# A change to a kernel

A Trainium2 kernel in raw Bass. Each change is traced through the code before it is run; then its result is given, and at the end why.

## The inputs

From the reference program:

~~~python
D_MODEL = 2048
BATCH = 1
SEQ = 256
DEPTH = 1
DEC_BATCH = 8
DEC_SEQ = 4
PAST_LEN = 1024
PAGE_SIZE = 128
MIX_WIDTH = D_MODEL
A_WIDTH = MIX_WIDTH // 2
A_GROUPS = 8
A_CH = A_WIDTH // A_GROUPS
A_CHUNK = 128
B_WIDTH = MIX_WIDTH - A_WIDTH
B_HEADS = 8
B_HEAD_DIM = B_WIDTH // B_HEADS
B_KV_HEADS = 2
B_GQA = B_HEADS // B_KV_HEADS
IDX_HEADS = 16
IDX_DIM = 64
TOPK_MAX = 256
Q_BLOCK = 128
REL_BUCKETS = 32
REL_MAX_DIST = 128
MEM_LEN = 256
MEM_HEADS = 4
MEM_HEAD_DIM = 128
MEM_WIDTH = MEM_HEADS * MEM_HEAD_DIM
N_GROUPS = 4
EXPERTS_PER_GROUP = 4
N_EXPERTS = N_GROUPS * EXPERTS_PER_GROUP
TOP_K_IN_GROUP = 2
EXPERT_FF = 512
EPS = 1e-6
IN_SIZES = (A_WIDTH, A_WIDTH, B_HEADS * B_HEAD_DIM, B_KV_HEADS * B_HEAD_DIM, B_KV_HEADS * B_HEAD_DIM, IDX_HEADS * IDX_DIM, IDX_DIM, IDX_HEADS)
IN_COLS = 2 * A_WIDTH + B_HEADS * B_HEAD_DIM + 2 * B_KV_HEADS * B_HEAD_DIM + IDX_HEADS * IDX_DIM + IDX_DIM + IDX_HEADS
kernel_name = 'hymba_gmlp_dsa_hmoe_decode_step'
~~~

The reference program's inputs, by name, type and shape:

~~~text
x_prompt: float32 [1, 256, 2048]
x_sample: float32 [8, 4, 2048]
cache_k: float32 [1, 80, 128, 2, 128]
cache_v: float32 [1, 80, 128, 2, 128]
cache_idx_k: float32 [1, 80, 128, 64]
cache_mem_k: float32 [1, 8, 256, 4, 128]
cache_mem_v: float32 [1, 8, 256, 4, 128]
page_table: int32 [8, 8]
mem_prompt: float32 [1, 256, 2048]
norm_mix: float32 [1, 2048]
w_in: float32 [1, 2048, 4688]
a_vnorm: float32 [1, 8, 128]
a_ws: float32 [1, 8, 128, 128]
a_b: float32 [1, 8, 128]
b_qnorm: float32 [1, 128]
b_knorm: float32 [1, 128]
rel_bias: float32 [32, 8]
w_out: float32 [1, 2048, 2048]
norm_mem: float32 [1, 2048]
mem_wq: float32 [1, 2048, 512]
mem_wk: float32 [1, 2048, 512]
mem_wv: float32 [1, 2048, 512]
mem_qnorm: float32 [1, 128]
mem_knorm: float32 [1, 128]
mem_wo: float32 [1, 512, 2048]
norm_ffn: float32 [1, 2048]
w_group: float32 [1, 2048, 4]
b_group: float32 [1, 4]
w_router: float32 [1, 2048, 16]
b_router: float32 [1, 16]
w_gate: float32 [1, 16, 2048, 512]
w_up: float32 [1, 16, 2048, 512]
w_down: float32 [1, 16, 512, 2048]
~~~

## The kernel

This version passes the check below. Parts that the changes do not touch are left out, as marked.

~~~python
import numpy as np
import concourse.bass as bass
from concourse import mybir
from contextlib import ExitStack
F32 = mybir.dt.float32
I32 = mybir.dt.int32
U32 = mybir.dt.uint32
ALU = mybir.AluOpType
ACT = mybir.ActivationFunctionType
AX = mybir.AxisListType
D = 2048
T = 256
NB, NS = 8, 4
R = NB * NS
NT = T + R
KT = D // 128
# ... lines 17 to 23 left out
CAP = 64
# ... lines 25 to 33 left out
NBLK = NBK + NOVF
# ... lines 35 to 38 left out
ROWS = (128, 128, R)
# ... lines 40 to 55 left out
def shape_constants():
    c = np.zeros((128, NCONST + NT), np.float32)
    def put(name, a):
        at, w = CONST_COLS[name]
        c[:a.shape[0], at:at + w] = a
# ... lines 61 to 94 left out
def decode_step(nc, consts, buckets, x_prompt, x_sample, cache_k, cache_v, cache_idx_k, cache_mem_k,
# ... lines 96 to 100 left out
    with ctx:
# ... lines 102 to 109 left out
        MSLOT = 4096
        ring = sb("ring", 6 * MSLOT)
        def slot(i):
            return ring[:, (i % NSLOT) * SLOT:(i % NSLOT + 1) * SLOT].rearrange("p (k n) -> p k n", k=4)
        cursor = [NSLOT * SLOT]
        def early(w):
            at = cursor[0]
            cursor[0] += w
            assert cursor[0] <= 6 * MSLOT
            return ring[:, at:at + w]
# ... lines 120 to 134 left out
        X = sb("X", 6144)
        hx = X[:, :].rearrange("p (t d) -> p t d", t=3)
# ... lines 137 to 140 left out
        NC = sb("NC", 2 * KT * NT)
        nT_ = NC[:, 0:KT * NT]
# ... lines 143 to 145 left out
        C_ = NC[:, KT * NT:2 * KT * NT]
        mixT = C_[:, :].rearrange("p (k t) -> p k t", k=KT)
        memT = C_[:, 0:4096].rearrange("p (k t) -> p k t", k=KT)
        XNN = sb("XNN", 4400 + 2048)
        XN = XNN[:, 0:4400]
# ... lines 151 to 153 left out
        hT2 = XNN[:, 0:KT * NT].rearrange("p (k t) -> p k t", k=KT)
        nT2 = mixT
        sq_sum, sq_tmp = XNN[:, 4608:4608 + NT], XNN[:, 4896:4896 + NT]
# ... lines 157 to 159 left out
        NAT = XNN[:, 4400:6448]
# ... lines 161 to 165 left out
        nine = sb("nine", MSLOT)
# ... lines 167 to 183 left out
        def cc(name, rows=128):
            at, w = CONST_COLS[name]
            return cst[0:rows, at:at + w]
        ident = cc("ident")
        PS = ctx.enter_context(nc.psum_tensor("PS", [128, 8, 512], F32))
        toep = dram("toep", [8, 128, 385])
        nsc = dram("nsc", [NT, D])
        xts = dram("xts", [128, KT * NT])
        sems = {}
        def S(name):
            if name not in sems:
                sems[name] = ctx.enter_context(nc.semaphore(name))
            return sems[name]
# ... lines 197 to 204 left out
        ITEM_OF = {(k, c): n for n, (k, c, _) in enumerate(ITEMS)}
        NITEM = len(ITEMS)
        N_OUT, N_MQ = ITEM_OF["out", 0], ITEM_OF["mq", 0]
# ... lines 208 to 290 left out
        PSF = PS[:, :, :].rearrange("p b n -> p (b n)")
        mvv = mv[:, :].rearrange("p (t c) -> p t c", t=2)
        mkTv = mkT[:, :].rearrange("p (h k) -> p h k", h=4)
        mqTv = mqT.rearrange("p (h t) -> p h t", h=4)
        SQv = SQ[:, :].rearrange("p (u k) -> p u k", u=4)
        UB = XN[:, 0:1024].rearrange("p (u k) -> p u k", u=4)
        PTU = XN[:, 3584:4096].rearrange("p (u c k) -> p u c k", u=2, c=2)
        PTU_m = X[:, 5632:6144].rearrange("p (u c k) -> p u c k", u=2, c=2)
        def mem_raw(b):
            return stageM[:, 1024 * b:1024 * b + 1024] if b < 4 else ring[:, 5 * MSLOT + 1024 * (b - 4):5 * MSLOT + 1024 * (b - 3)]
        def mem_keys(b):
            x = XN[:, 1024 * b:1024 * b + 1024] if b < 4 else C_[:, 1024 * (b - 4):1024 * (b - 3)] if b < 6 else \
                XNN[:, 5424:6448] if b == 6 else X[:, 4608:5632]
            return x.rearrange("p (h k) -> p h k", h=4)
        def mem_values(b):
            return mem_raw(b).rearrange("p (r c) -> p r c", r=2)
        PBm = XN[:, 0:256]
        PTm = XN[:, 256:512].rearrange("p (r k) -> p r k", r=2)
        m_rows = XN[:, 1024:2048]
# ... lines 310 to 318 stand in the diff
        NL = len(LOTS)
        def lot_of(wv, e, part):
            return wv[e, :, part * MSLOT:(part + 1) * MSLOT] if wv is down_v else wv[e, :, part, :]
        xg = nT_[:, 0:D].rearrange("p (b d) -> p b d", b=2)
        XT = C_[:, 1536:2560].rearrange("p (i h r) -> p i h r", i=8, h=2)
        XT2 = mkT[:, 0:1024].rearrange("p (i h r) -> p i h r", i=8, h=2)
        gain_x = gcol[:, 48:64].rearrange("p (h i) -> p i h", h=2).unsqueeze(3).broadcast_to([128, 8, 2, CAP])
        sg, hid = C_[:, 2560:3072], C_[:, 3072:3584]
        hT = C_[:, 3584:3840].rearrange("p (f r) -> p f r", f=4)
        hTs = C_[:, 4416:4416 + 4 * STRIP].rearrange("p (f r) -> p f r", f=4)
        sg_star, hid_star = SQ[:, 0:256], SQ[:, 256:512]
        ysb = XN[:, 0:2048].rearrange("p (b x) -> p b x", b=2)
        tabS = sb("tabS", NBLK, U32)
        tabF = small[:, 256:256 + 3 * NBLK]
        rnk, s32, l32, later = (small[:, 352 + 16 * i:368 + 16 * i] for i in range(4))
        strips = small[:, 416:424].rearrange("p (s b) -> p s b", s=2)
# ... lines 335 to 350 left out
        def rows_of(b):
            return XT2 if b == BSTAR + 1 else XT
# ... lines 353 to 358 left out
        hot0, rank0, passed0 = natS[:, 64:256].rearrange("p (t r) -> p t r", t=3), natS[:, 24:27], natS[:, 28:31]
# ... lines 360 to 364 left out
        NLOT = NEXP * NL
        HELD = [(NLOT - 2 + i) % NRING for i in range(2)]
        SPARE = [i for i in range(NRING) if i not in HELD][:NL]
        FREED = NLOT + NRING - 2
# ... lines 369 to 410 left out
        def _(sp):
            for t in range(2):
                sp.dma_start(hx[:, t, :], x_prompt[0, t * 128:(t + 1) * 128, :]).then_inc(S(f"x_in{t}"), 16)
            sp.dma_start(hx[0:R, 2, :], x_sample.rearrange("b s d -> (b s) d")).then_inc(S("x_in2"), 16)
            n = 0
            for kind, c, wv in ITEMS + [("wo", c, wo_v[:, :, c * 512:(c + 1) * 512]) for c in range(4)]:
                if (kind, c) == ("out", 2):
                    rw = routeW.rearrange("p (k n) -> p k n", k=KT)
                    sp.wait_ge(S("routew_zero"), 1)
                    for cols, w in ((rw[:, :, 0:4], w_group), (rw[:, :, 4:20], w_router)):
                        sp.dma_start(cols, w[0].rearrange("(k p) n -> p k n", p=128)).then_inc(S("routew_in"), 16)
                    for cols, b in ((routeB[:, 0:4], b_group), (routeB[:, 4:20], b_router)):
                        sp.dma_start(cols, bass.AP(b.tensor, 0, [[0, 128], [1, b.shape[1]]])).then_inc(S("routew_in"), 16)
                if n == 0:
                    sp.dma_start(W80, wv).then_inc(S("w80_in"), 16)
                    n = 4
                    continue
                for q in range(4 if kind != "wo" else 1):
                    if n >= 2 * NSLOT:
                        sp.wait_ge(S("ring_free"), n - NSLOT + 1)
                    sp.dma_start(slot(n)[:, :, 0:wv.shape[2]], wv[:, 4 * q:4 * q + 4, :])\
                        .then_inc(S(f"ring_in{n % NSLOT}"), 16)
                    n += 1
                    if n == 9:
                        sp.wait_ge(S("x_laid_v"), 4)
                        sp.wait_ge(S("x_laid_a"), 8)
                        sp.dma_start(xts, C_).then_inc(S("xT_saved"), 16)
                        for t in range(2):
                            sp.dma_start(memX[:, t, :], mem_prompt[0, t * 128:(t + 1) * 128, :]).then_inc(S(f"mem_in{t}"), 16)
            sp.wait_ge(S("stored_in6"), 16 * 5)
            for e in range(NEXP):
                expert = e
                if e == NFIXED:
                    sp.wait_ge(S("hot_ready"), 3)
                if e >= NFIXED:
# ... lines 446 to 451 stand in the diff
                    sp.dma_start(ring_at[lot % NRING], lot_of(wv, expert, part)).then_inc(S(f"moe_in{lot % NRING}"), 16)
            sp.wait_ge(S("route_ready"), 1)
            nov = sp.value_load(ids_nov, min_val=0, max_val=NOVF)
            sp.wait_ge(S("moe_free"), FREED)
            with sp.Fori(0, NOVF) as b:
                with sp.If(b < nov):
                    e = sp.value_load(ids[0:1, bass.ds(b + 91, 1)], min_val=0, max_val=NEXP - 1)
                    for i, (wv, part) in enumerate(LOTS):
                        sp.wait_ge(S("moe_free"), b * NL + (FREED - NL + i + 1))
                        sp.dma_start(ring_at[SPARE[i]], lot_of(wv, e, part)).then_inc(S(f"moe_in{SPARE[i]}"), 16)
            for n, (t, x) in enumerate(LAST):
                sp.wait_ge(S("y_ready"), n + 1)
                y, row = (y_prompt, t * 128) if t < 2 else (y_sample, 0)
                sp.dma_start(bass.AP(y.tensor, row * D + 512 * x, [[D, ROWS[t]], [1024, 2], [1, 512]]),
                             hx[0:ROWS[t], t, :].rearrange("p (h x c) -> p h x c", h=2, x=2)[:, :, x, :])\
                    .then_inc(S("y_stored"), 16)
            sp.wait_ge(S("y_stored"), 16 * len(LAST))
        @block.gpsimd
        def _(pool):
# ... lines 471 to 482 left out
            for j in range(13):
                if j == 3:
                    pool.wait_ge(S("ring_free"), 4 * N_OUT)
# ... lines 486 to 489 left out
                elif j < 12:
# ... lines 491 to 512 left out
            for t in range(3):
                pool.wait_ge(S("row_out"), 4 * t + 4)
                pool.dma_start(nsc[t * 128:t * 128 + ROWS[t], :], hx[0:ROWS[t], t, :]).then_inc(S("n_out"), 16)
# ... lines 516 to 518 left out
            def block_rows(b, buf, done):
                nc.gpsimd.indirect_dma_start(xg[:, buf, :], None, nsc.rearrange("t (h d) -> (t h) d", h=2),
                                             bass.IndirectOffsetOnAxis(ap=tabS[:, b:b + 1], axis=0),
                                             bounds_check=2 * NT - 1, oob_is_err=False).then_inc(S(done), 16)
            for b in range(1, NBK):
                if b >= 2:
                    pool.wait_ge(S("xt_ready"), b - 1)
                block_rows(b, b % 2, f"xg_in{b % 2}")
            pool.wait_ge(S("route_ready"), 1)
            nov = pool.value_load(ids_nov, min_val=0, max_val=NOVF)
            for b in range(NOVF):
                with pool.If(nov > b):
                    pool.wait_ge(S("xt_ready"), NBK + b)
                    block_rows(NBK + b, 1, "ov_x")
        @block.tensor
        def _(pe):
# ... lines 535 to 538 left out
            def first_rows():
                for t in range(3):
                    pe.wait_ge(S(f"x_in{t}"), 16)
                    for q in range(4):
# ... lines 543 to 547 left out
                        for i in range(4):
                            k = 4 * q + i
                            last = tr(PS[:, g % 8, 128 * i:128 * i + ROWS[t]], hx[0:ROWS[t], t, 128 * k:128 * k + 128],
                                      ident[0:ROWS[t], 0:ROWS[t]])
# ... lines 552 to 557 left out
            def row_scales():
                pe.wait_ge(S("rs_diag"), 2)
                for t in range(3):
                    last = mm(PS[:, 6, t * 128:t * 128 + ROWS[t]], ones_row[0:ROWS[t], :],
                              rs_diag[0:ROWS[t], t * 128:t * 128 + ROWS[t]], start=True, stop=True)
# ... lines 563 to 568 left out
            def products(n):
# ... lines 570 to 576 left out
                for q in range(4):
# ... lines 578 to 580 left out
                    for k in range(4):
                        kt = 4 * q + k
                        if n == 0:
# ... lines 584 to 587 left out
                            continue
# ... lines 589 to 600 left out
                    last.then_inc(S("ring_free"), 1)
# ... lines 602 to 606 left out
            def fold(n):
# ... lines 608 to 610 left out
                if n == 0:
                    for t in range(3):
                        last = tr(bank[0:ROWS[t], width * t:width * t + width], spart[0:width, t * 128:t * 128 + ROWS[t]],
# ... lines 614 to 723 left out
            def first_keys(b):
                pe.wait_ge(S("acc_out"), N_OUT - 1)
                for c in range(2):
                    for half in range(2):
# ... lines 728 to 730 left out
                        elif g >= 2:
# ... lines 732 to 763 left out
            def memory_rows():
                for t in range(2):
                    pe.wait_ge(S(f"mem_in{t}"), 16)
                    for q in range(4):
                        bank = group()
                        for i in range(4):
                            last = tr(bank[:, 128 * i:128 * i + 128], memX[:, t, 4 * q + i:D:KT], ident)
# ... lines 771 to 875 left out
            pe.nop().then_inc(S("moe_free"), 2)
            def turned(n, q, j, lhs, src, width=4):
# ... lines 878 to 886 left out
            for c in range(4):
                for q in range(4):
                    next_slot()
                    for j in range(4):
                        if c and q == 0:
                            pe.wait_ge(S("h_add"), 4 * (c - 1) + j + 1)
                        last = turned(N_OUT + c, q, j, None, mixT)
                        if q == 3 and j < 3:
                            last.then_inc(S("h_sum"), 1)
                    last.then_inc(S("ring_free"), 1)
# ... lines 897 to 915 left out
            for q in range(4):
                next_slot()
                pe.wait_ge(S("h_laid"), 4 * q + 4)
                for h in range(4):
                    last = turned(N_MQ, q, h, None, nT)
                    if q == 3 and h < 3:
                        last.then_inc(S("q_turned"), 1)
                    if q < 3 and h == 3:
                        last.then_inc(S("ring_free"), 1)
# ... lines 925 to 938 left out
            last.then_inc(S("ring_free"), 1)
# ... lines 940 to 1009 left out
            pe.nop().then_inc(S("moe_free"), 2)
            pe.wait_ge(S("unit_o_free"), len(UNITS_M))
            pe.nop().then_inc(S("moe_free"), 1)
            pe.wait_ge(S("m_laid"), 2)
            pe.wait_ge(S("routew_in"), 64)
            def router(c):
                pe.wait_ge(S("h_laid"), KT + 4 * c + 4)
                for j in range(4):
                    kt = 4 * c + j
                    last = mm(PS[32 * j:32 * j + 32, 6, 0:NT], routeW[:, 32 * kt:32 * kt + 32], nT2[:, kt, :],
                              start=c == 0, stop=c == 3)
                return last
            for c in range(4):
                next_slot()
                for j in range(4):
                    if c:
                        pe.wait_ge(S("h_add"), KT + 4 * (c - 1) + j + 1)
                    last = turned(N_MQ + 1 + c, 0, j, None, moT, 1)
                    if j < 3:
                        last.then_inc(S("h_sum"), 1)
                    if c and j == 1:
# ... lines 1031 to 1036 stand in the diff
            for t in range(3):
                for sq in (sq_sum, sq_tmp):
                    last = mm(PS[0:ROWS[t], 7, t:t + 1], sq[:, t * 128:t * 128 + ROWS[t]], cc("ones")[:, 0:1],
                              start=sq is sq_sum, stop=sq is sq_tmp)
            last.then_inc(S("h_sums"), 1)
            pe.wait_ge(S("r_sums_sb"), 1)
            for t in range(3):
                last = mm(PS[0:ROWS[t], 4, 20 * t:20 * t + 20], logitT[:, t * 128:t * 128 + ROWS[t]], cc("fold")[:, 0:20],
                          start=True, stop=True)
            last.then_inc(S("r_ready"), 1)
            def turn_rows(t):
                for q in range(4):
                    g = 4 * t + q
                    if g >= 4:
                        pe.wait_ge(S("row_out"), g - 3)
                    for i in range(4):
                        last = tr(PS[0:ROWS[t], q, 128 * i:128 * i + 128], hT2[:, 4 * q + i, t * 128:t * 128 + ROWS[t]], ident)
# ... lines 1054 to 1063 stand in the diff
            def slot_table(bank, a, z):
                for half in range(2):
                    for n in range(6):
                        rows = ROWS[n % 3]
                        last = mm(PS[64 * half:64 * half + 64, bank, 0:z - a], row_hot[0:rows, n, :], blk_tab[0:rows, n, a:z],
                                  start=n == 0, stop=n == 5)
                return last
            def keep_clock(n):
                for i in range(n):
# ... lines 1073 to 1085 stand in the diff
                    put = tr if i else mm
                    last = put(PS[:, i // 4, (i % 4) * 128:(i % 4) * 128 + 128], xg[:, k, i:D // 2:8], ident)
                return last
            def combine(k, s, banks):
                for half in range(2):
                    rows = slice(64 * half, 64 * half + 64)
                    if s < 4:
                        t, x = s // 2, s % 2
                        last = mm(PS[:, banks + half, :], slot_w[rows, k, 128 * t:128 * t + 128],
                                  ysb[rows, k, 512 * x:512 * x + 512], start=True, stop=True)
                    else:
                        for x in range(2):
                            last = mm(PS[32 * x:32 * x + 32, banks + half, :], slot_w[rows, k, T:NT],
                                      ysb[rows, k, 512 * x:512 * x + 512], start=True, stop=True)
                return last
            def combine_step(k, s):
                if s == 0:
                    if k < NFULL - 1:
                        pe.wait_ge(S("y_out_psum"), k + 1)
                    elif k == BSTAR:
# ... lines 1106 to 1113 left out
                    pe.wait_ge(S("y_out_psum"), b + (NFULL + 1))
                pe.wait_ge(S("comb_free"), b * NCOMB_OV + (NCOMB_IN + s))
                for half in range(2):
                    rows = slice(64 * half, 64 * half + 64)
                    last = mm(PS[:, 6 + half, :], slot_w[rows, 0, TOKENS[s // 2]:TOKENS[s // 2] + 128],
                              ysb[rows, 0, 512 * (s % 2):512 * (s % 2) + 512], start=True, stop=True)
                last.then_inc(S("comb"), 1)
            def lots_of(landed, g):
                return [landed(2 * g + half).rearrange("p (k n) -> p k n", k=8) for half in range(2)]
            def full_products(x, weights, kt):
                for half in range(2):
                    last = mm(PS[64 * half:64 * half + 64, 2, :], x[:, kt % 8, kt // 8, :], weights[half][:, kt % 8, :],
                              start=kt == 0, stop=kt == KT - 1)
                    yield last
            def strip_products(x, sub, bank, weights, kt):
                for c in range(4):
# ... lines 1130 to 1137 stand in the diff
                        weights = lots_of(landed, kt // 8)
# ... lines 1139 to 1144 stand in the diff
                    for kt in range(8 * g, 8 * g + 8):
                        if kt % 3 == 2:
                            between(kt // 3)
                        for last in full_products(XT, weights, kt):
                            pass
                    for kt in range(8 * g, 8 * g + 8):
                        for c, last in enumerate(strip_products(XT2, 0, 3, weights, kt)):
                            if kt % 8 == 7 and c % 2:
                                last.then_inc(S("moe_free"), 1)
            def light_gate_up(x, sub, landed, between):
                for kt in range(KT):
                    if kt % 3 == 2:
                        between(kt // 3)
                    if kt % 8 == 0:
                        weights = lots_of(landed, kt // 8)
                    for c, last in enumerate(strip_products(x, sub, 2, weights, kt)):
                        if kt % 8 == 7 and c % 2:
                            last.then_inc(S("moe_free"), 1)
# ... lines 1163 to 1174 left out
            def last_combine(t, x, banks):
                for half in range(2):
                    rows = slice(64 * half, 64 * half + 64)
                    last = mm(PS[0:ROWS[t], banks + half, :], slot_w[rows, (NBK - 1) % 2, t * 128:t * 128 + ROWS[t]],
# ... lines 1179 to 1191 left out
            def down(landed, bank=4, between=lambda: None):
                for q in range(2):
                    if q:
                        between()
                    w = landed(4 + q).rearrange("p (f n) -> p f n", f=2)
                    for f in range(2 * q, 2 * q + 2):
                        last = down_products(bank, w, f)
                    last.then_inc(S("moe_free"), 1)
            def star_down(landed):
                for q in range(2):
                    w = landed(4 + q).rearrange("p (f n) -> p f n", f=2)
                    for f in range(2 * q, 2 * q + 2):
                        down_products(4, w, f)
                    for f in range(2 * q, 2 * q + 2):
                        last = strip_down(1, w, f)
                    last.then_inc(S("moe_free"), 1)
            def light_down(bank, landed, done):
                for q in range(2):
                    w = landed(4 + q).rearrange("p (f n) -> p f n", f=2)
                    for f in range(2 * q, 2 * q + 2):
                        last = strip_down(bank, w, f)
                    done(last, q)
# ... lines 1214 to 1231 stand in the diff
                    slot_table(7, 0, 3 * NBLK).then_inc(S("route_sum"), 1)
            def gap(p):
                if p == 0:
                    return tables
                return lambda s: combine_step(COMBINED_IN[p], s) if p in COMBINED_IN and s < 4 else None
            for p in range(NEXP):
                b, sub = block_of(p), sub_of(p)
                if p == PSTAR:
                    pe.wait_ge(S("xt_laid"), BSTAR + 2)
                    star_gate_up(lots_at(p), gap(p))
                    pe.wait_ge(S("hidden"), PSTAR + 1)
                    hidden_t(2).then_inc(S("ht_ready"), 1)
                    combine_step(COMBINED_IN[p], 4)
                    pe.wait_ge(S("hidden"), PSTAR + 2)
                    strip_hidden_t(hid_star).then_inc(S("ht_ready"), 1)
# ... lines 1247 to 1255 stand in the diff
                    hidden_t().then_inc(S("ht_ready"), 1)
                    if p:
                        combine_step(p - 1, 4)
                    pe.wait_ge(S("ht_laid"), p + 1)
                    if p:
                        pe.wait_ge(S("y_out_psum"), p)
                    down(lots_at(p), between=(lambda: None) if p else (lambda: block_rows_t(1)))
                    continue
                light_gate_up(rows_of(b), sub, lots_at(p), gap(p))
                if sub and b + 1 < NBK:
                    pe.wait_ge(S("y_strips"), strips_before(p))
                    block_rows_t(b + 1)
                pe.wait_ge(S("hidden"), hidden_of(p))
                strip_hidden_t(hid).then_inc(S("ht_ready"), 1)
                if b + 1 == BSTAR and sub:
                    block_rows_t(BSTAR + 1)
                if p in COMBINED_IN:
                    combine_step(COMBINED_IN[p], 4)
                if p == NEXP - 1:
                    pe.wait_ge(S("route_ready"), 1)
                    pe.wait_ge(S("comb_free"), NCOMB_IN)
                    nov = pe.value_load(ids_nov, min_val=0, max_val=NOVF)
                    with pe.If(nov > 0):
                        with pe.Fori(0, NOVF) as o:
# ... lines 1280 to 1286 stand in the diff
                                pe.wait_ge(S("xt_laid"), o + (NBK + 1))
                                gate_up(landed, lambda s: None)
                                pe.wait_ge(S("hidden"), o + (NEXP + 2))
                                hidden_t(2).then_inc(S("ht_ready"), 1)
                                pe.wait_ge(S("ht_laid"), o + (NEXP + 2))
                                down(landed, 0)
                                for s in range(NCOMB_OV):
                                    combine_over(o, s)
                                pe.wait_ge(S("comb_free"), o * NCOMB_OV + (NCOMB_IN + NCOMB_OV))
                pe.wait_ge(S("ht_laid"), hidden_of(p))
                if p < NEXP - 1:
                    light_down(4 + sub, lots_at(p), lambda last, q: last.then_inc(S("moe_free"), 1))
                else:
                    light_down(4 + sub, lots_at(p), lambda last, q: last.then_inc(S("y_last"), 1))
            pe.wait_ge(S("y_strips"), 2 * (NLIGHT + 1))
            for n, (t, x) in enumerate(LAST[:4]):
# ... lines 1303 to 1311 left out
        def _(act):
# ... lines 1313 to 1320 left out
            def row_squares():
                for t in range(2):
# ... lines 1323 to 1325 left out
                    A(nT_[:, 0:D], hx[:, t, :], ACT.Square, accum_out=xss[:, t:t + 1]).then_inc(S("rowsq"), 1)
                for t in range(1, 3):
                    for q in range(4):
                        act.wait_ge(S("xr_ready"), 4 * t + q + 1)
                        rows = PS[:, (4 * t + q) % 8, :].rearrange("p (k t) -> p k t", k=4)[:, :, 0:ROWS[t]]
                        A(xT[:, 4 * q:4 * q + 4, t * 128:t * 128 + ROWS[t]], rows, ACT.Copy).then_inc(S("x_laid_a"), 1)
# ... lines 1332 to 1338 left out
            def evacuate(n):
                kind, c, _ = ITEMS[n]
                b, ps = n % 2, 3 * (n % 2)
                act.wait_ge(S("ring_free"), 4 * (n + 1))
# ... lines 1343 to 1359 left out
                elif kind == "mv":
# ... lines 1361 to 1383 left out
            def item_layout(n):
# ... lines 1385 to 1406 left out
                elif c in (4, 5):
# ... lines 1408 to 1490 left out
            act.preload_act_table(ACT.Square)
# ... lines 1492 to 1553 left out
            act.preload_act_table(ACT.Exp)
            for b in range(3, 8):
# ... lines 1556 to 1561 left out
                if b == 4:
                    act.wait_ge(S("s_max"), 1)
                    A(PB[:, 0, :], PSF[:, 0:NKEY], ACT.Exp, bias=st_neg[:, 0:1], accum_out=st_sum[:, 0:1])\
                        .then_inc(S("s_exp"), 1)
            g = 32
            for x in range(2):
                if x:
                    act.wait_ge(S("s_max"), 2)
                    A(PB[:, 1, :], PSF[:, 1536:1536 + NKEY], ACT.Exp, bias=st_neg[:, 1:2], accum_out=st_sum[:, 1:2])\
# ... lines 1571 to 1598 left out
            for h in range(4):
                if h < 3:
                    act.wait_ge(S("q_turned"), h + 1)
                else:
                    act.wait_ge(S("ring_free"), 4 * N_MQ + 4)
# ... lines 1604 to 1639 left out
                for h in range(4):
                    last = A(moT[:, h, T:NT].rearrange("p (b z q) -> p b z q", b=4, z=2)[:, :, z, :],
                             PS[:, 7 - z, 128 * h:128 * h + 128].rearrange("p (b z h q) -> p b z h q", b=4, z=2, h=4)[:, :, z, h, :],
                             ACT.Copy)
                last.then_inc(S("m_laid"), 1)
            for k in range(KT):
                act.wait_ge(S("h_add"), KT + k + 1)
                A(nT2[:, k, :], hT2[:, k, :], ACT.Copy, scale=gcol[:, 32 + k:33 + k]).then_inc(S("h_laid"), 1)
            act.wait_ge(S("r_sums"), 1)
            act.dma_start(iota_t, consts[:, NCONST:NCONST + NT]).then_inc(S("iota_in"), 16)
            A(logitT, PS[:, 6, 0:NT], ACT.Copy).then_inc(S("r_sums_sb"), 1)
            def rows_out(g):
                t, q = g // 4, g % 4
                act.wait_ge(S("row_turned"), g + 1)
                A(hx[0:ROWS[t], t, 512 * q:512 * q + 512], PS[0:ROWS[t], q, :], ACT.Copy).then_inc(S("row_out"), 1)
            for g in range(12):
# ... lines 1656 to 1664 stand in the diff
                act.wait_ge(S("moe_free"), NL * p + NRING + 4)
                A(sg[64:128, :], PS[0:64, 2, :], ACT.Silu, scale=tabF[0:64, at:at + 1]).then_inc(S("silu"), 1)
            def full_hidden(p, bank):
                act.wait_ge(S("ht_ready"), p + 1)
                A(hT, PS[:, bank, 0:256].rearrange("p (f r) -> p f r", f=4), ACT.Copy).then_inc(S("ht_laid"), 1)
            def strip_hidden(n):
                act.wait_ge(S("ht_ready"), n)
                A(hTs, PS[:, 3, 0:4 * STRIP].rearrange("p (f r) -> p f r", f=4), ACT.Copy).then_inc(S("ht_laid"), 1)
            def strip_rows(b, sub, bank):
                act.wait_ge(S("comb"), NCOMB * (b - 1))
                for x in range(2):
                    last = A(ysb[64 + STRIP * sub:64 + STRIP * sub + STRIP, b % 2, 512 * x:512 * x + 512],
                             PS[64 + 32 * x:96 + 32 * x, bank, :], ACT.Copy)
                last.then_inc(S("y_strips"), 1)
            for p in range(NEXP):
# ... lines 1680 to 1683 left out
                elif p == PSTAR:
                    full_silu(p)
                    A(sg_star[64:128, :], PS[0:64, 3, 0:256], ACT.Silu,
# ... lines 1687 to 1689 left out
                    act.wait_ge(S("moe_free"), NL * p + NRING + NL)
                    strip_rows(BSTAR + 1, 0, 1)
                else:
                    act.wait_ge(S("moe_free"), NL * p + NRING + 4)
                    A(sg[64:128, 0:256], PS[0:64, 2, 0:256], ACT.Silu,
                      scale=strips[0:64, sub, b + 1 - NFULL:b + 2 - NFULL]).then_inc(S("silu"), 1)
                    strip_hidden(hidden_of(p))
                    if p < NEXP - 1:
                        act.wait_ge(S("moe_free"), NL * p + NRING + NL)
# ... lines 1699 to 1701 left out
            with act.Fori(0, NOVF) as b:
                with act.If(b < nov):
                    act.wait_ge(S("moe_free"), b * NL + (FREED + 4))
                    act.wait_ge(S("ov_rs"), b + 1)
                    A(sg[64:128, :], PS[0:64, 2, :], ACT.Silu, scale=over_rs[0:64, :]).then_inc(S("silu"), 1)
# ... lines 1707 to 1713 left out
        def _(dve):
# ... lines 1715 to 1727 left out
            def first_rows():
# ... lines 1729 to 1736 left out
                own(STT(nT_[0:R, D:2 * D], hx[0:R, 2, :], 1.0, hx[0:R, 2, :], ALU.mult, ALU.mult, accum_out=xss[0:R, 2:3]))
# ... lines 1738 to 1741 left out
                rsqrt(xrs, rx, xss, 1.0 / D, rt)
                for t in range(3):
                    last = TS(rs_diag[0:ROWS[t], t * 128:t * 128 + ROWS[t]], ident[0:ROWS[t], 0:ROWS[t]], xrs[0:ROWS[t], t:t + 1],
# ... lines 1745 to 1764 left out
            def norm_item(n):
# ... lines 1766 to 1774 left out
                elif kind == "mk":
                    x = nat[:, b, :, :].rearrange("p t (g d) -> p (t g) d", d=128)
                    group_norm(x, 0, 8, bc(gh[:, 384:512], 1, [128, 8, 128])).then_inc(S("normed"), 1)
                elif c == 6:
# ... lines 1779 to 1783 left out
                elif c in (2, 3):
# ... lines 1785 to 1885 left out
            between = {7: (8,), 11: (9,), 15: (10, 11)}
            for u in range(16):
                own_unit(u)
                for n in between.get(u, ()):
# ... lines 1890 to 1892 left out
                if u not in between:
# ... lines 1894 to 1908 left out
            def sample_max(x):
                dve.wait_ge(S("s_logits"), x + 1)
                V.tensor_reduce(st_neg[:, x:x + 1], PSF[:, 1536 * x:1536 * x + NKEY], AXX, ALU.max, negate=True).then_inc(S("s_max"), 1)
# ... lines 1912 to 1926 left out
            def add_squares(h, k, stage):
                if k == 0:
                    own(TT(sq_sum, h, h, ALU.mult))
                elif k < KT - 2:
                    own(TT(sq_tmp, h, h, ALU.mult))
                    own(TT(sq_sum, sq_sum, sq_tmp, ALU.add))
                elif k == KT - 2:
# ... lines 1934 to 1939 left out
            for k in range(KT):
                if k % 4 < 3:
                    dve.wait_ge(S("h_sum"), k // 4 * 3 + k % 4 + 1)
                else:
                    dve.wait_ge(S("ring_free"), 4 * (N_OUT + k // 4 + 1))
# ... lines 1945 to 1949 left out
            rsqrt(h_rs, h_x, PS[:, 5, 0:34], 1.0 / D, h_t)
# ... lines 1951 to 1979 left out
            for u in range(len(UNITS_M) + 1):
                if u < len(UNITS_M):
# ... lines 1982 to 1985 left out
                    at = slice(u % 4, u % 4 + 1)
                    own(V.tensor_reduce(st_max[:, at], PS[:, u % 2, 0:256], AXX, ALU.max))
                    STT(st_neg[:, at], st_max[:, at], -1.0, q_rs[:, 4 * t + h:4 * t + h + 1], ALU.mult, ALU.mult)\
# ... lines 1989 to 1992 left out
                if v >= 0:
                    at = slice(v % 4, v % 4 + 1)
                    dve.wait_ge(S("unit_exp"), MU + v + 1)
                    own(V.reciprocal(st_inv[:, at], st_sum[:, at]))
                    TS(SQv[:, v % 4, :], SQv[:, v % 4, :], st_inv[:, at], None, ALU.mult).then_inc(S("unit_normed"), 1)
# ... lines 1998 to 2008 left out
            for k in range(KT):
                if k % 4 < 3:
                    dve.wait_ge(S("h_sum"), 12 + k // 4 * 3 + k % 4 + 1)
                else:
                    dve.wait_ge(S("ring_free"), 4 * (N_MQ + 1) + k // 4 + 1)
# ... lines 2014 to 2017 left out
            rsqrt(xrs, rx, PS[:, 7, 0:3], 1.0 / D, rt)
            dve.wait_ge(S("routew_in"), 64)
            dve.wait_ge(S("r_ready"), 1)
            for t in range(3):
                own(STT(LG[0:ROWS[t], t, :], PS[0:ROWS[t], 4, 20 * t:20 * t + 20], xrs[0:ROWS[t], t:t + 1], routeB[0:ROWS[t], :],
# ... lines 2023 to 2048 left out
            dve.wait_ge(S("route_sum"), 1)
# ... lines 2050 to 2052 left out
            TT(hot0, bc(cc("iota_r"), 1, [128, 3, CAP]), bc(rank0, 2, [128, 3, CAP]), ALU.is_equal).then_inc(S("hot_ready"), 1)
# ... lines 2054 to 2067 left out
            own(STT(over_row, under, float(CAP), limit, ALU.mult, ALU.subtract))
            own(TS(beyond, rnk, float(1 - NFULL), 0.0, ALU.add, ALU.max))
            own(TS(place, rnk, float(CAP), float(-ROW0), ALU.mult, ALU.add))
            own(STT(place, beyond, float(STRIP - CAP), place, ALU.mult, ALU.add))
            own(TT(place, place, later, ALU.add))
            own(STT(place, s32, BSTAR * CAP / STRIP, place, ALU.mult, ALU.add))
            own(TT(block_at, place, over_row, ALU.subtract))
            own(TT(near, rank, bc(limit, 1, [128, 3, 16]), ALU.is_lt))
            own(TT(far_row, rank, bc(over_row, 1, [128, 3, 16]), ALU.add))
            own(TT(near, near, bc(block_at, 1, [128, 3, 16]), ALU.mult))
            own(TT(far_row, far_row, near, ALU.add))
            own(TT(per_pick(picks3), per_pick(AA3), both(far_row), ALU.mult))
            own(V.tensor_reduce(e_val, picks3, AXX, ALU.add))
            own(TS(ids_slot, e_val, 1.0, float(ROW0), ALU.mult, ALU.add))
            own(TS(ids_blk, ids_slot, 6, None, ALU.logical_shift_right))
            own(TS(ids_slot, ids_slot, CAP - 1, None, ALU.bitwise_and))
# ... lines 2084 to 2091 stand in the diff
                x = [128, 2, 3, NBLK]
                return TT(per_pick(out), per_pick(blk_hot), ap.unsqueeze(1).unsqueeze(3).broadcast_to(x), ALU.mult)
            own(by_token(blk_tok, cc("tok")))
            own(by_token(blk_rs, xrs))
            dve.wait_ge(S("r_exp"), 1)
            own(V.tensor_reduce(r_sum, RX[:, :, 0:4], AXX, ALU.add))
            own(STT(r_sum, RX[:, :, 4], 1.0, r_sum, ALU.add, ALU.mult))
            own(V.reciprocal(w_tok[:, 0:3], r_sum))
            own(TT(w_tok[:, 3:6], RX[:, :, 4], w_tok[:, 0:3], ALU.mult))
            TT(blk_wgt, blk_hot, bc(w_tok, 2, [128, 6, NBLK]), ALU.mult).then_inc(S("hot_ready"), 1)
            own(STT(at_place, later[0:1, :], 1.0 / (CAP + STRIP), rnk[0:1, :], ALU.mult, ALU.add))
            own(STT(at_place, s32[0:1, :], PSTAR / STRIP, at_place, ALU.mult, ALU.add))
            own(TT(who, bc(at_place, 1, [1, 16, 16]), bc(cc("iota_e", 1), 2, [1, 16, 16]), ALU.is_equal))
# ... lines 2105 to 2111 stand in the diff
            dve.wait_ge(S("iota_in"), 16)
            def slot_weights(k, token, weight):
                return TS(slot_w[:, k, :], iota_t, token, weight, ALU.is_equal, ALU.mult)
            def add_rows(s, banks=6):
                t, x = s // 2, s % 2
                if s < 4:
                    out = hx[:, t, :].rearrange("p (h x c) -> p h x c", h=2, x=2)[:, :, x, :]
                    return TT(out, out, PS[:, banks:banks + 2, :], ALU.add)
                for x in range(2):
                    out = hx[0:R, 2, :].rearrange("p (h x c) -> p h x c", h=2, x=2)[:, :, x, :]
                    last = TT(out, out, PS[32 * x:32 * x + 32, banks:banks + 2, :], ALU.add)
                return last
            def combined(k, steps):
                for s in steps:
                    dve.wait_ge(S("comb"), NCOMB * k + s + 1)
                    add_rows(s).then_inc(S("comb_free"), 1)
# ... lines 2128 to 2143 left out
            def full_hidden(p):
                dve.wait_ge(S("silu"), p + 1)
                at = 2 * NBLK + block_of(p)
                STT(hid[64:128, :], PS[64:128, 2, :], tabF[64:128, at:at + 1], sg[64:128, :],
                    ALU.mult, ALU.mult).then_inc(S("hidden"), 1)
            def full_rows(p):
                dve.wait_ge(S("moe_free"), NL * p + NRING + NL)
                V.tensor_copy(ysb[:, block_of(p) % 2, :], PSF[:, 2048:3072]).then_inc(S("y_out_psum"), 1)
# ... lines 2152 to 2156 left out
            def next_rows(b, x):
                dve.wait_ge(S("xt_ready"), b + 1)
                lay_rows(x).then_inc(S("xt_laid"), 1)
            for p in range(NEXP):
# ... lines 2161 to 2165 left out
                if p < NFULL - 1:
# ... lines 2167 to 2169 left out
                    next_rows(p + 1, XT)
                    full_rows(p)
                elif p == PSTAR:
# ... lines 2173 to 2179 left out
                else:
# ... lines 2181 to 2189 left out
                    if p < NEXP - 1:
                        dve.wait_ge(S("moe_free"), NL * p + NRING + NL)
                        strip_rows(b, sub, 4 + sub)
            nov = dve.value_load(ids_nov, min_val=0, max_val=NOVF)
            with dve.Fori(0, NOVF) as b:
                with dve.If(b < nov):
                    dve.wait_ge(S("xt_ready"), b + (NBK + 1))
                    lay_rows().then_inc(S("xt_laid"), 1)
# ... lines 2198 to 2202 left out
                    dve.wait_ge(S("moe_free"), b * NL + (FREED + NL))
                    V.tensor_copy(ysb[:, 0, :], PSF[:, 0:1024]).then_inc(S("y_out_psum"), 1)
                    for s in range(NCOMB_OV):
# ... lines 2206 to 2208 left out
                        else:
                            out = hx[0:R, 2, :].rearrange("p (h x c) -> p h x c", h=2, x=2)[:, :, s - 4, :]
# ... lines 2211 to 2214 left out
            for n, (t, x) in enumerate(LAST):
                dve.wait_ge(S("last_comb"), min(n, 4) + 1)
                out = hx[0:ROWS[t], t, :].rearrange("p (h x c) -> p h x c", h=2, x=2)[:, :, x, :]
# ... lines 2218 to 2223 left out
_OUTS = [(1, T, D), (NB, NS, D), (1, 1, T, 2, 128), (1, 1, T, 2, 128), (1, 1, T, 64), (1, 1, 256, 4, 128),
# ... lines 2225 to 2242 left out
~~~

## The check

Each version is built for the chip and then run in the instruction-level simulator with its race detector on. The run must end, and the outputs must be finite and agree with the reference within bounds. A version can fail by a data race, a semaphore race, a deadlock, NaN or inf, wrong values, a read of memory that it has not written, or a refusal by the build. The simulator fills memory that was never written with NaN and refuses most reads of bytes that still belong to an earlier tile.

## Change 1, to the kernel above

~~~diff
--- before.py
+++ after.py
@@ -310,9 +310,12 @@
         KEYCUT = ((0, 512), (512, 1024), (1024, NKEY))
         AXX = AX.X
         WHERE = (3, 4, 5, 2, 0, 1)
-        ring_at = [ring[:, MSLOT * i:MSLOT * (i + 1)] for i in WHERE] + [XNN[:, 2352:2352 + MSLOT], NC[:, D:D + MSLOT]]
+        ring_at = [ring[:, MSLOT * i:MSLOT * (i + 1)] for i in WHERE] + [NC[:, D:D + MSLOT], XNN[:, 2352:2352 + MSLOT]]
         ring_at.insert(4, nine[:, :])
         NRING = len(ring_at)
+        QUARTERED = (NRING, NRING + 1)
+        def landings(lot):
+            return 16 * (lot // NRING + 1 + 3 * (lot % NRING in [x % NRING for x in QUARTERED] and lot >= NRING))
         gate_v, up_v = (w[0].rearrange("e (h p k) n -> e p h (k n)", h=2, p=128) for w in (w_gate, w_up))
         down_v = w_down[0].rearrange("e (p k) n -> e p (k n)", p=128)
         LOTS = [(w, h) for h in range(2) for w in (gate_v, up_v)] + [(down_v, q) for q in range(2)]
@@ -446,6 +449,19 @@
                     expert = sp.value_load(ids_order[:, e:e + 1], min_val=0, max_val=NEXP - 1)
                 for i, (wv, part) in enumerate(LOTS):
                     lot = NL * e + i
+                    if lot == QUARTERED[0]:
+                        for q in range(4):
+                            if q < 3:
+                                sp.wait_ge(S("quarter_free"), q + 1)
+                            for x in QUARTERED:
+                                wx, px = LOTS[x - NL * e]
+                                if q == 3:
+                                    sp.wait_ge(S("moe_free"), x + 1)
+                                sp.dma_start(ring_at[x % NRING][:, MSLOT // 4 * q:MSLOT // 4 * (q + 1)],
+                                             lot_of(wx, expert, px)[:, MSLOT // 4 * q:MSLOT // 4 * (q + 1)])\
+                                    .then_inc(S(f"moe_in{x % NRING}"), 16)
+                    if lot in QUARTERED:
+                        continue
                     sp.wait_ge(S("moe_free"), lot + 1)
                     if lot == 4:
                         sp.wait_ge(S("stored_mv0"), 16)
@@ -1031,6 +1047,8 @@
                         router(c - 1)
                 last.then_inc(S("ring_free"), 1)
                 ring_n[0] += 1
+                if c == 1:
+                    pe.nop().then_inc(S("moe_free"), 1)
             router(3).then_inc(S("r_sums"), 1)
             pe.nop().then_inc(S("moe_free"), 2)
             pe.wait_ge(S("h_squares"), 4)
@@ -1054,10 +1072,10 @@
                     last.then_inc(S("row_turned"), 1)
             for t in range(3):
                 turn_rows(t)
+            pe.nop().then_inc(S("moe_free"), 1)
             pe.wait_ge(S("picked"), 1)
             for at, lhs, a, z in ((0, "rank", 0, 48), (16, "ones", 0, 32), (32, "ones", 0, 16)):
                 last = mm(PS[:, 5, at:at + z - a], cc(lhs), AS[:, :, :].rearrange("p t e -> p (t e)")[:, a:z], start=at == 0, stop=at == 32)
-            last.then_inc(S("moe_free"), 2)
             for t in range(3):
                 last = mm(PS[:, 5, 48:64], cc("ones"), AS[:, t, :], start=t == 0, stop=t == 2)
             last.then_inc(S("route_sum"), 1)
@@ -1073,13 +1091,15 @@
                     mm(PS[:, 6, :], ident, cst[:, 128:640], start=True, stop=True)
             pe.wait_ge(S("row_out"), 12)
             pe.wait_ge(S("hot_ready"), 1)
-            for x in range(2):
-                for t in range(3):
-                    for half in range(2):
-                        at = half * 1024 + x * 512
-                        last = mm(PS[64 * half:64 * half + 64, 2 + x, :], hot0[0:ROWS[t], t, :], hx[0:ROWS[t], t, at:at + 512],
-                                  start=t == 0, stop=t == 2)
-                last.then_inc(S("route_sum"), 1)
+            for g in range(4):
+                for i in range(2 * g, 2 * g + 2):
+                    for h in range(2):
+                        for t in range(3):
+                            last = mm(PSF[:, 128 * i + 64 * h:128 * i + 64 * h + 64],
+                                      hx[0:ROWS[t], t, D // 2 * h + i:D // 2 * (h + 1):8], hot0[0:ROWS[t], t, :],
+                                      start=t == 0, stop=t == 2)
+                if g % 2:
+                    last.then_inc(S(("first_turned", "xt_ready")[g // 2]), 1)
             keep_clock(1)
             def rows_t(k):
                 for i in range(8):
@@ -1130,8 +1150,10 @@
                     last = mm(PS[32 * c:32 * c + 32, bank, 0:256], x[:, kt % 8, kt // 8, STRIP * sub:STRIP * sub + STRIP],
                               weights[c // 2][:, kt % 8, 256 * (c % 2):256 * (c % 2) + 256], start=kt == 0, stop=kt == KT - 1)
                     yield last
-            def gate_up(landed, between):
+            def gate_up(landed, between, quarters=False):
                 for kt in range(KT):
+                    if quarters and kt == 4:
+                        pe.wait_ge(S("xt_laid"), 1)
                     if kt % 3 == 2:
                         between(kt // 3)
                     if kt % 8 == 0:
@@ -1139,6 +1161,8 @@
                     for last in full_products(XT, weights, kt):
                         if kt % 8 == 7:
                             last.then_inc(S("moe_free"), 1)
+                    if quarters and kt in (1, 3, 5):
+                        last.then_inc(S("quarter_free"), 1)
             def star_gate_up(landed, between):
                 for g in range(2):
                     weights = lots_of(landed, g)
@@ -1214,18 +1238,13 @@
             def lots_at(p):
                 def landed(i):
                     lot = NL * p + i
-                    pe.wait_ge(S(f"moe_in{lot % NRING}"), 16 * (lot // NRING + 1))
+                    pe.wait_ge(S(f"moe_in{lot % NRING}"), landings(lot))
                     return ring_at[lot % NRING]
                 return landed
             def block_rows_t(b):
-                if b:
-                    pe.wait_ge(S(f"xg_in{b % 2}"), 16 * ((b + 1) // 2))
-                    pe.wait_ge(S("xt_laid"), b)
-                else:
-                    pe.wait_ge(S("row_out"), 14)
+                pe.wait_ge(S(f"xg_in{b % 2}"), 16 * ((b + 1) // 2))
+                pe.wait_ge(S("xt_laid"), b)
                 rows_t(b % 2).then_inc(S("xt_ready"), 1)
-            block_rows_t(0)
-            keep_clock(1)
             def tables(s):
                 if s == 2:
                     pe.wait_ge(S("hot_ready"), 2)
@@ -1247,9 +1266,12 @@
                     pe.wait_ge(S("ht_laid"), PSTAR + 2)
                     star_down(lots_at(p))
                     continue
-                pe.wait_ge(S("xt_laid"), b + 1)
+                if p:
+                    pe.wait_ge(S("xt_laid"), b + 1)
+                else:
+                    pe.wait_ge(S("first_laid"), 1)
                 if p < NFULL - 1:
-                    gate_up(lots_at(p), gap(p))
+                    gate_up(lots_at(p), gap(p), quarters=p == 0)
                     if p:
                         block_rows_t(p + 1)
                     pe.wait_ge(S("hidden"), p + 1)
@@ -1280,7 +1302,7 @@
                             with pe.If(o < nov):
                                 def landed(i):
                                     lots = len(range(SPARE[i], NLOT, NRING))
-                                    pe.wait_ge(S(f"moe_in{SPARE[i]}"), o * 16 + 16 * (lots + 1))
+                                    pe.wait_ge(S(f"moe_in{SPARE[i]}"), o * 16 + landings(SPARE[i] + NRING * lots))
                                     return ring_at[SPARE[i]]
                                 pe.wait_ge(S("ov_x"), o * 16 + 16)
                                 rows_t(1).then_inc(S("xt_ready"), 1)
@@ -1656,9 +1678,7 @@
                 rows_out(g)
             act.wait_ge(S("r_shifted"), 1)
             A(RX, RX, ACT.Exp).then_inc(S("r_exp"), 1)
-            for x in range(2):
-                act.wait_ge(S("route_sum"), x + 2)
-                A(xg[:, 0, 512 * x:512 * x + 512], PS[:, 2 + x, :], ACT.Copy).then_inc(S("row_out"), 1)
+            act.preload_act_table(ACT.Silu)
             act.wait_ge(S("tab_ready"), 2)
             def full_silu(p):
                 at = 2 * NBLK + block_of(p)
@@ -2084,8 +2104,10 @@
             def lay_rows(x=XT):
                 return TT(x, PSF[:, 0:1024].rearrange("p (i h r) -> p i h r", i=8, h=2), gain_x, ALU.mult)
             dve.wait_ge(S("gcol_in"), 16)
-            dve.wait_ge(S("xt_ready"), 1)
-            lay_rows().then_inc(S("xt_laid"), 1)
+            for x, turned, laid in ((0, "first_turned", "first_laid"), (1, "xt_ready", "xt_laid")):
+                dve.wait_ge(S(turned), 1)
+                TT(XT[:, 4 * x:4 * x + 4, :, :], PS[:, x, :].rearrange("p (i h r) -> p i h r", i=4, h=2),
+                   gain_x[:, 4 * x:4 * x + 4, :, :], ALU.mult).then_inc(S(laid), 1)
             own(TT(blk_hot, bc(cc("iota_r")[:, 0:NBLK], 1, [128, 6, NBLK]), bc(ids_blk, 2, [128, 6, NBLK]), ALU.is_equal))
             own(TT(row_hot, bc(cc("iota_r"), 1, [128, 6, CAP]), bc(ids_slot, 2, [128, 6, CAP]), ALU.is_equal))
             def by_token(out, ap):
@@ -2105,7 +2127,7 @@
             own(TT(who, who, bc(cc("iota_e", 1), 1, [1, 16, 16]), ALU.mult))
             own(V.tensor_reduce(at_place, who, AXX, ALU.add))
             V.tensor_copy(ids_order, at_place).then_inc(S("hot_ready"), 1)
-            dve.wait_ge(S("route_sum"), 4)
+            dve.wait_ge(S("route_sum"), 2)
             TS(tabS[:, :], PS[:, 7, 0:NBLK], 2.0, cc("half"), ALU.mult, ALU.add).then_inc(S("tab_ready"), 1)
             V.tensor_copy(tabF, PS[:, 7, 0:3 * NBLK]).then_inc(S("tab_ready"), 1)
             dve.wait_ge(S("tab_ready"), 2)
~~~

### Trace

1. Hunks in order.
- Slots: `ring_at` swaps its last two entries. Index 7 is now NC[2048:6144] and index 8 is XNN[2352:6448]. `QUARTERED`=(9,10), since NRING = 6+2+1 = 9. `landings` is new.
- SP: lots 9 and 10 go as four quarter DMAs each, behind `quarter_free`.
- PE: a nop increments `moe_free` by 1 after c==1, another after `turn_rows`, and the +2 on the rank matmul goes.
- PE: the first block is gathered already transposed into banks 0 and 1, signalling `first_turned` and `xt_ready`.
- `gate_up` gains `quarters`. `landed` uses `landings`. `block_rows_t(0)` and one `keep_clock` go. p=0 waits for `first_laid`. The overflow `landed` changes.
- ACT: two copies into xg go and a Silu preload comes in.
- DVE: XT is laid in two halves, and the `route_sum` wait drops from 4 to 2.

2. `moe_free` count. Before: nops 2, 2, 1, then 2 after `router(3)`, then 2 on the rank matmul, total 9. After: 2, 2, 1, 1 (c==1), 2, 1, total 9. Lot L waits for L+1. Lot 5 (slot 5, ring part 0) now opens at 6, lots 6 and 7 (ring part 1, NC) at 8, and lot 8 (XNN) at 9. FREED and the later `NL * p + NRING + ...` waits keep their base of 9.

3. Is ring part 0 idle after c==1? The loader sets n=4 after W80 and starts waiting at `n >= 2 * NSLOT`, with `n - NSLOT + 1`. This fits NSLOT=4, so wo chunk c sits in slot c. With four rows of 512 a slot is 2048 wide, so slots 0 and 1 are columns 0..4095, exactly ring part 0. Chunks 0 and 1 are read at c=0 and c=1. The region is right.

4. Does the nop prove those reads complete? It stands directly behind `last.then_inc(S("ring_free"), 1)`. The Trainium skill (PSUM) states that a nop is a sequencer instruction whose increment can fire while a matmul is in flight. MATMULs complete in order, but that does not carry to the nop. The old nop after `router(3)` was covered otherwise: `router(3)` waits `h_laid`, which follows chunk 3's `ring_free`. The new one has no such chain for its last product. On the chip this is a weak order; the DMA's start-up (about 0.6 µs) far exceeds one matmul. Whether the detector counts a PE nop as following PE's earlier reads is not shown. The older nops at lines 876 and 1010 have their preceding lines left out. The suspicion stays open.

5. The same question at XNN. `turn_rows(2)` ends with transposes of `hT2` k=12..15, columns 3456..4607, inside 2352:6448, and then comes the nop. Groups up to 7 are known complete through `row_out` 8. The last four groups rest on PE order alone, as in step 4. sq_sum and sq_tmp (4608..5183) are read before `h_sums`, much earlier, so they are covered by those row_out waits.

6. NC[2048:6144] opens after `router(3)`. It covers nT_ columns from 2048 and C_[0:1536], which is nT2 k=0..5. Only `router(0)` and `router(1)` read those; `router(1)` runs inside c=2, before that chunk's `ring_free`, and the chain h_add, h_laid, `router(3)` follows it. XT starts at C_[1536], outside. xg is nT_[0:2048], outside. The places of logitT, LG and other temporaries are left out, so no fault can be drawn from them.

7. Quarter DMAs. Lots 0 and 1 hold gate and up for kt 0..7, 512 columns per kt. Quarter 0 is k=0,1. `quarter_free` rises after the second half's matmul at kt=1, 3 and 5, opening quarters 0, 1 and 2. Quarter 3 waits moe_free 10 and 11, given by the two halves at kt=7. These increments ride on matmuls, so they mark completion. Lots 9 and 10 have i=3 and 4: up half 1 and down part 0. Both `lot_of` forms give 4096 columns, sliced by 1024. SP then skips both lots, and lot 11 waits 12, which kt=15 gives.

8. `landings`. Lot 0: 16. Lot 9: 16·(2+3)=80, equal to 16+64. Lot 18: 16·6=96. Lot 2: 16, and lot 11: 32. In overflow, SPARE=[0,1,2,3,6,7]; slot 0 has 11 lots (0..90), so the argument is 99 and the wait is 16·(12+3)=240 for o=0. Landed by then: 176+48, plus the new 16, is 240. Exact.

9. Gather. Group (i,h) writes PSF columns 128i+64h..+63, with lhsT hx columns 1024h+i step 8, giving [128,64]. The layout `(i h r)` equals the one `rows_t` made. Each t sequence starts and stops before the next, so clearing the bank's bits harms no open sum. i=0..3 is bank 0, i=4..7 is bank 1. g=1 gives `first_turned`, g=3 `xt_ready`. DVE reads bank 0 while PE writes bank 1, so no collision. Earlier ACT reads of banks 0..3 close with `row_out` 12; hot0 closes with `hot_ready` 1.

10. XT halves. kt 0..3 read i=0..3 after `first_laid`; kt=4 waits `xt_laid` 1; kt=8 returns to i=0, already laid. `tables(2)` runs at kt=8 and needs `hot_ready` 2, which DVE reaches without PE's products. No cycle.

11. Removed waits. ACT's copies were `row_out` 13 and 14, used only by the removed branch in printed lines. `route_sum` is now rank 1 and slot table 2, matching DVE's 2. Pool's b=2 gather waits `xt_ready` 1 and writes xg buffer 0, which block 0 no longer reads. `block_rows_t(1)` waits `xt_laid` 1, so both banks have been read. Bank 2 for p=0 is idle since ACT's rows. The Silu preload follows Exp on ACT in order.

12. The counts, landings, layout and bank handovers agree. The riskiest new accesses are the lot 5 and lot 8 DMAs, released by nops behind PE reads; only PE order stands there, and no printed line shows the detector rejecting it. A data race is the main alternative. The forecast is a pass, with that reservation.

Verdict before the run: it passes the check (chance of passing: 62 in 100).

### Result

The version failed with a data race.

~~~text
RaceCondition: Single-core race (core 0)
WRITE(ring) without proper synchronization with prior op READ(ring) which is PE instruction #1703, but this WRITE is only synchronized with PE instructions through #1702. The current op is SDMA packets on HWDGE queue of SP (qSPDynamicHW) engines 0,1,2,3,4,5,6,7,8,9,10,11,12,13,14,15 (#84 on engine 0).
Prior Instruction I-3208 :  PE Matmult wait:S[h_add]>=17 out=[dt.float32@PS_set:[[4096, 128], [1, 288]]] in=[dt.float32@NC_set:[[9216, 128], [1, 288]], dt.float32@ring_set+2048:[[24576, 128], [1, 128]]] start_tensor_calc=True stop_tensor_calc=False tile_size=(128, 128) tile_position=(0, 0) 
Current Instruction I-211 :  SP DMACopy wait:S[moe_free]>=6 out=[dt.float32@ring_set:[[24576, 128], [1, 4096]]] in=[dt.float32@in_w_down_set+4096:[[8192, 128], [1, 4096]]] queue=qSPDynamicHW mode=Copy oob_is_err=True cce_op=AluOpType.bypass single_packet=False ant_dge_precooked=True  update:S[moe_in5]+=16
~~~

## Trying a fix

Steps 4 and 5 found it. I-3208, `h_add` 17, is c=1, j=0, reading slot 1; I-211 is lot 5, `moe_free` 6. PE's proof ends at #1702, chunk 0. Each nop needs a completion wait: c=2's `h_add` 24 supplies chunk 1's; `row_out` 12 covers `turn_rows`.

~~~diff
--- before.py
+++ after.py
@@ -1048,5 +1048,5 @@
                 last.then_inc(S("ring_free"), 1)
                 ring_n[0] += 1
-                if c == 1:
+                if c == 2:
                     pe.nop().then_inc(S("moe_free"), 1)
             router(3).then_inc(S("r_sums"), 1)
@@ -1073,4 +1073,5 @@
             for t in range(3):
                 turn_rows(t)
+            pe.wait_ge(S("row_out"), 12)
             pe.nop().then_inc(S("moe_free"), 1)
             pe.wait_ge(S("picked"), 1)
~~~

At c=2 PE has already waited for `h_add` 24, which follows chunk 1's `ring_free`, so lot 5 starts after both chunks are read. `row_out` 12 follows all twelve turned groups, and ACT needs nothing later from PE for it. The total stays 9. What remains is a hidden race in the early NC or XNN landing with temporaries whose places are left out; that risk is moderate. Chance of passing: 77 in 100.

The patched version passed the check.

The pass shows that the check accepts both hunks together; neither was run alone, so the XNN hunk is not proven, and the patched version was not run on a chip. The patch cures the fault. DVE's wait for chunk 1's `ring_free` at k=7 is printed; the increment to `h_add` 24 is in the left-out lines 2014 to 2017, so that it follows that wait is inferred. Lot 5's release moves behind chunk 2's issue, and `row_out` 12 also holds PE for ACT's copies, where `row_turned` 12 would do.

## Why change 1 failed

The deciding rule is on the Trainium skill's PSUM page: a nop's increment follows dispatch of earlier matmuls, not their completion. Before the change, lot 5 opened behind `router(3)`, whose `h_laid` wait comes after chunk 3's products, and the XNN landing, which was lot 7 then, behind an increment on the rank matmul itself. On a chip the DMA may overwrite weights still being read; whether a run on a chip would show it was not tried.

The trace in hindsight. Step 4 found the pair and the rule, then left it open: "Whether the detector counts a PE nop as following PE's earlier reads is not shown." The rule it had cited already denied completion, and DMA start-up time is no ordering. Its "for its last product" is also too narrow: the printed waits prove chunk 0 at most, so every chunk 1 product was unproven. Step 12 then forecast a pass on the absence of a rejecting line.

Step 5 named a second fault of the same kind, lot 8 into XNN behind the nop after `turn_rows`, and left it open too. By the printed lines it is real unless `NFIXED`, whose value is left out, is small enough that SP waits for `hot_ready` 3 before lot 8; that count follows a matmul behind `turn_rows`. No run reported it. Step 5 gives columns for k=12..15 alone, but its "last four groups" rightly leaves group 10 open as well: at t=2 that group reads k=8..11, and its part of columns 2304..3455 lies inside 2352:6448. The patched version waits for `row_out` 12 before that nop.

To carry over. When a change moves a buffer's release earlier or off a matmul onto a PE nop, list what PE has already waited for or drained at that nop: reads not covered by such a chain or by an explicit drain are unordered with a DMA that waits for that nop alone. The release must rest on an increment attached to the last reading matmul, to a later matmul or to a drain, or on an explicit drain behind that matmul or a wait for something that follows that matmul's completion.
